# Reordering of the FFN trip schedule around the two seven-product blocks, across the unit lists and all five engine queues

A Trainium2 kernel in raw Bass, reviewed for correctness before it was run.

## The reference

~~~python
import math
import jax, jax.numpy as jnp
from jax import lax
import numpy as np
D_MODEL = 1024
BATCH = 1
SEQ = 256
DEPTH = 2
MIX_A = 512
SGU_GROUPS = 4
SGU_DG = MIX_A // SGU_GROUPS
CHUNK = 128
N_Q_HEADS = 8
N_KV_HEADS = 2
HEAD_DIM = 64
GQ = N_Q_HEADS // N_KV_HEADS
MIX_B = N_Q_HEADS * HEAD_DIM
MIX_WIDTH = MIX_A + MIX_B
WINDOW = 128
BLOCK = 128
N_BUCKETS = 32
MAX_DISTANCE = 128
D_FF = 2816
IN_COLS = 2 * MIX_A + MIX_B + 2 * N_KV_HEADS * HEAD_DIM
EPS = 1e-6
NEG_INF = -1e30
kernel_name = "hybrid_sgu_swa_macaron_encoder"
def _rmsnorm(x, g):
    x32 = x.astype(jnp.float32)
    inv = lax.rsqrt(jnp.mean(x32 * x32, axis=-1, keepdims=True) + EPS)
    return (x32 * inv).astype(x.dtype) * g
def _swiglu(h, w_in, w_out):
    gu = h @ w_in
    gate, up = jnp.split(gu, 2, axis=-1)
    return (jax.nn.silu(gate) * up) @ w_out
def _t5_bucket(rel):
    nb = N_BUCKETS // 2
    ret = (rel > 0).astype(np.int32) * nb
    n = np.abs(rel)
    max_exact = nb // 2
    large = max_exact + (np.log(np.maximum(n, 1).astype(np.float32) / max_exact)
                         / math.log(MAX_DISTANCE / max_exact) * (nb - max_exact)).astype(np.int32)
    large = np.minimum(large, nb - 1)
    return ret + np.where(n < max_exact, n, large).astype(np.int32)
def _spatial_gating(a_proj, norm_g, w_s, b_s):
    B, S, _ = a_proj.shape
    z = jax.nn.gelu(a_proj)
    u, v = jnp.split(z, 2, axis=-1)
    v = _rmsnorm(v.reshape(B, S, SGU_GROUPS, SGU_DG), norm_g.reshape(SGU_GROUPS, SGU_DG))
    vc = v.reshape(B, S // CHUNK, CHUNK, SGU_GROUPS, SGU_DG)
    s = jnp.einsum('gpq,bcqgd->bcpgd', w_s, vc) + b_s.T[:, :, None]
    return u * s.reshape(B, S, MIX_A)
def _windowed_gqa(q, k, v, q_g, k_g, sink, rel_bias):
    B, S, _ = q.shape
    nB = S // BLOCK
    q = _rmsnorm(q.reshape(B, S, N_Q_HEADS, HEAD_DIM), q_g)
    k = _rmsnorm(k.reshape(B, S, N_KV_HEADS, HEAD_DIM), k_g)
    v = v.reshape(B, S, N_KV_HEADS, HEAD_DIM)
    pad = ((0, 0), (BLOCK, BLOCK), (0, 0), (0, 0))
    kp = jnp.pad(k, pad).reshape(B, nB + 2, BLOCK, N_KV_HEADS, HEAD_DIM)
    vp = jnp.pad(v, pad).reshape(B, nB + 2, BLOCK, N_KV_HEADS, HEAD_DIM)
    kw = jnp.concatenate([kp[:, :-2], kp[:, 1:-1], kp[:, 2:]], axis=2)
    vw = jnp.concatenate([vp[:, :-2], vp[:, 1:-1], vp[:, 2:]], axis=2)
    qb = q.reshape(B, nB, BLOCK, N_KV_HEADS, GQ, HEAD_DIM)
    s = jnp.einsum('bnqhgd,bnkhd->bnhgqk', qb, kw).astype(jnp.float32) * (HEAD_DIM ** -0.5)
    rel = np.arange(3 * BLOCK)[None, :] - BLOCK - np.arange(BLOCK)[:, None]
    bias = rel_bias[_t5_bucket(rel)]
    bias = jnp.transpose(bias, (2, 0, 1)).reshape(N_KV_HEADS, GQ, BLOCK, 3 * BLOCK).astype(jnp.float32)
    key_pos = np.arange(nB)[:, None] * BLOCK + np.arange(3 * BLOCK)[None, :] - BLOCK
    valid = (np.abs(rel) <= WINDOW)[None] & ((key_pos >= 0) & (key_pos < S))[:, None, :]
    s = jnp.where(jnp.asarray(valid)[None, :, None, None], s + bias, NEG_INF)
    sink_l = sink.astype(jnp.float32).reshape(N_KV_HEADS, GQ)[None, None, :, :, None, None]
    m = jnp.maximum(jnp.max(s, axis=-1, keepdims=True), sink_l)
    p = jnp.exp(s - m)
    p = p / (jnp.sum(p, axis=-1, keepdims=True) + jnp.exp(sink_l - m))
    o = jnp.einsum('bnhgqk,bnkhd->bnqhgd', p.astype(vw.dtype), vw)
    return o.reshape(B, S, MIX_B)
def setup_inputs(seed: int = 0) -> dict:
    key = jax.random.key(seed)
    ks = jax.random.split(key, 20)
    f = jnp.float32
    nrm = lambda k, shape, scale: jax.random.normal(k, shape, f) * scale
    gain = lambda k, shape: 1.0 + 0.05 * jax.random.normal(k, shape, f)
    return {
        "x": jax.random.normal(ks[0], (BATCH, SEQ, D_MODEL), f),
        "ffn1_norm": gain(ks[1], (DEPTH, D_MODEL)),
        "ffn1_w_in": nrm(ks[2], (DEPTH, D_MODEL, 2 * D_FF), D_MODEL ** -0.5),
        "ffn1_w_out": nrm(ks[3], (DEPTH, D_FF, D_MODEL), D_FF ** -0.5),
        "mix_norm": gain(ks[4], (DEPTH, D_MODEL)),
        "w_mix_in": nrm(ks[5], (DEPTH, D_MODEL, IN_COLS), D_MODEL ** -0.5),
        "sgu_norm": gain(ks[6], (DEPTH, MIX_A)),
        "sgu_w": nrm(ks[7], (DEPTH, SGU_GROUPS, CHUNK, CHUNK), 0.5 * CHUNK ** -0.5),
        "sgu_b": gain(ks[8], (DEPTH, SGU_GROUPS, CHUNK)),
        "q_norm": gain(ks[9], (DEPTH, HEAD_DIM)),
        "k_norm": gain(ks[10], (DEPTH, HEAD_DIM)),
        "sink": nrm(ks[11], (DEPTH, N_Q_HEADS), 0.5),
        "rel_bias": nrm(ks[12], (N_BUCKETS, N_Q_HEADS), 0.5),
        "w_mix_out": nrm(ks[13], (DEPTH, MIX_WIDTH, D_MODEL), MIX_WIDTH ** -0.5),
        "ffn2_norm": gain(ks[14], (DEPTH, D_MODEL)),
        "ffn2_w_in": nrm(ks[15], (DEPTH, D_MODEL, 2 * D_FF), D_MODEL ** -0.5),
        "ffn2_w_out": nrm(ks[16], (DEPTH, D_FF, D_MODEL), D_FF ** -0.5),
    }
def reference(x, ffn1_norm, ffn1_w_in, ffn1_w_out, mix_norm, w_mix_in, sgu_norm, sgu_w, sgu_b,
              q_norm, k_norm, sink, rel_bias, w_mix_out, ffn2_norm, ffn2_w_in, ffn2_w_out):
    for l in range(DEPTH):
        x = x + 0.5 * _swiglu(_rmsnorm(x, ffn1_norm[l]), ffn1_w_in[l], ffn1_w_out[l])
        h = _rmsnorm(x, mix_norm[l])
        p = h @ w_mix_in[l]
        a_proj = p[..., :2 * MIX_A]
        q = p[..., 2 * MIX_A:2 * MIX_A + MIX_B]
        kv_w = N_KV_HEADS * HEAD_DIM
        k = p[..., 2 * MIX_A + MIX_B:2 * MIX_A + MIX_B + kv_w]
        v = p[..., 2 * MIX_A + MIX_B + kv_w:]
        out_a = _spatial_gating(a_proj, sgu_norm[l], sgu_w[l], sgu_b[l])
        out_b = _windowed_gqa(q, k, v, q_norm[l], k_norm[l], sink[l], rel_bias)
        x = x + jnp.concatenate([out_a, out_b], axis=-1) @ w_mix_out[l]
        x = x + 0.5 * _swiglu(_rmsnorm(x, ffn2_norm[l]), ffn2_w_in[l], ffn2_w_out[l])
    return x
_drawn_inputs = setup_inputs
def setup_inputs(seed=0):
    import zlib
    import numpy as np
    out = dict(_drawn_inputs(seed))
    spreads = {}
    factors = {'sgu_norm': 3.929, 'q_norm': 8.0, 'k_norm': 8.0, 'sink': 8.0}
    for name, (base, spread) in spreads.items():
        noise = np.random.default_rng([zlib.crc32(name.encode()), seed]).standard_normal(out[name].shape)
        drawn = base * np.exp(spread * noise) if base else spread * noise
        out[name] = __import__('jax').numpy.asarray(drawn.astype(out[name].dtype))
    for name, factor in factors.items():
        out[name] = (out[name] * factor).astype(out[name].dtype)
    return out
~~~

## The kernel before

This version passed the check below.

Parts that the change does not touch are left out, as marked.

~~~python
from contextlib import ExitStack
import numpy as np
import concourse.bass as bass
from concourse import mybir
F32 = mybir.dt.float32
F32R = mybir.dt.float32r
BF16 = mybir.dt.bfloat16
ACT = mybir.ActivationFunctionType
ALU = mybir.AluOpType
AX_X = mybir.AxisListType.X
P = 128
EPS = 1e-6
NEG_INF = -1e30
WINDOW = 128
N_BUCKETS = 32
MAX_DISTANCE = 128
SLOTS = 5
RAW = 5
UNIT = 2048
FC = 256
OUT_TILES = (4, 6, 0, 2)
QUADS = (3, 7)
SINGLES = (0, 1, 2, 5, 6, 9, 10)
TERMS = ("B11", "T1", "T2", "T3", "B22", "B21", "T4")
FIRST_OUT = {3: 1, 7: 4}
MIX = ("KV", "Q0", "Q1", "V0", "V1", "U0", "U1", "M0", "M1", "M2", "M3")
LAYERS = 2
def quad_of(c):
    return {3: 3, 4: 3, 7: 7, 8: 7}.get(c)
def stage_made(s):
    def inner(c):
        return [(s, "in", c, 0), (s, "in", c, 1)]
    def quad(c):
        term = {n: (s, "sum", c, n) for n in TERMS}
        return [term["B11"], (s, "out", FIRST_OUT[c]), term["T1"], (s, "in", c + 2, 0), term["T2"], (s, "out", c - 1), term["T3"],
                (s, "in", c + 2, 1), term["B22"], term["B21"], term["T4"], (s, "in", c + 3, 0), (s, "out", c + 2),
                (s, "in", c + 3, 1), (s, "out", c)]
    return [*inner(0), *inner(1), (s, "out", 0), *inner(2), *quad(3), *quad(7), (s, "out", 8), (s, "out", 10)]
def stage_used(s):
    made = stage_made(s)
    if s > 0:
        made.remove((s, "out", 0))
        made.insert(made.index((s, "in", 2, 0)) + 1, (s, "out", 0))
    return made
def whole(stage):
    out = []
    for L in range(LAYERS):
        out += stage(2 * L) + [(2 * L, "mix", n) for n in MIX] + stage(2 * L + 1)
    return out
MADE, USED = whole(stage_made), whole(stage_used)
NTH_MADE = {u: i for i, u in enumerate(MADE)}
NTH_USED = {u: i for i, u in enumerate(USED)}
def loads_of(u):
    if u[1] != "sum":
        return [u]
    return [(u[0], "sum", u[2], n) for n in {"B11": ("B11",), "T1": ("B12",), "T2": ("B22",), "B21": ("B21",)}.get(u[3], ())]
LAST_READ = {"B11": "T4", "B12": "T3", "B21": "T4", "B22": "B22"}
def freed_by(load):
# ... lines 59 to 70 left out
RAW_SLOT, RAW_BEFORE, RAW_COUNT = places()
RAW_OF = {"B11": "B11", "B21": "B21", "B22": "B22", "T1": "B11", "T2": "B11", "T4": "B11", "T3": "B12"}
HT_SLOT = {0: 0, 1: 1, 2: 0, 5: 1, 3: 0, 4: 1, 6: 0, 9: 1, 7: 0, 8: 1, 10: 0}
HT_BEFORE = {5: 1, 6: 3, 9: 4, 3: 5, 7: 9}
# ... lines 75 to 88 left out
SILU_ORDER = counts(lambda s: both((0, 1, 2, 5, 3, 6, 9, 7, 10)))
H_ORDER = SILU_ORDER
HT_ORDER = H_ORDER
HT_PSUM_ORDER = counts(lambda s: [(c, t) for c in (0, 10) if not by_trip(s, c) for t in range(2)])
TRIP_ORDER = counts(lambda s: [(c,) for c in (0, 1, 2, 5, 3, 6, 9, 7) if by_trip(s, c)])
TRIP_B_ORDER = counts(lambda s: [(c,) for c in QUADS])
GU_ORDER = counts(lambda s: [(c,) for c in SINGLES])
ADD_ORDER = counts(lambda s: [(c, n) for c in QUADS for n in ("T1", "T2", "T3", "T4")])
SNAP_ORDER = counts(lambda s: [(c, n) for c in QUADS for n in ("s1", "s2", "s3")])
SUM_ORDER = counts(lambda s: [(c, n) for c in QUADS for n in ("up1", "up0", "gate0")])
# ... lines 99 to 122 left out
FILLS = ["k0", "k1", "q0", "q1", "p0a", "p0b", "p1a", "p1b", "p2a", "p2b", "p3a", "p3b"]
ROW_HALVES = (slice(0, 64), slice(64, 128))
BY_ACT = [n for n in FILLS if not n.endswith("b")]
BY_DVE = [n for n in FILLS if n.endswith("b") or n[0] in "kq"]
PROJ = ["KV", "Q", "V", "U"]
TAKEN = ["KV0", "KV1", "Q0", "Q1", "V0", "V1", "U0", "U1"]
NORMED = ["K0", "K1", "Q0", "Q1", "V0", "V1"]
def encoder(nc, x, ffn1_norm, ffn1_w_in, ffn1_w_out, mix_norm, w_mix_in, sgu_norm, sgu_w, sgu_b,
            q_norm, k_norm, sink, rel_bias, w_mix_out, ffn2_norm, ffn2_w_in, ffn2_w_out, out):
    _, S, D = x.shape
    DEPTH = ffn1_w_in.shape[0]
    DFF = ffn1_w_out.shape[1]
    NCH = DFF // FC
    MIX_A = sgu_norm.shape[1]
    NG = sgu_w.shape[1]
    HD = q_norm.shape[1]
    NH = sink.shape[1]
    KT = D // P
# ... lines 141 to 147 left out
    RELS = 2 * S - 1
    COPIES = 16
    x_rows = nc.dram_tensor("x_rows", (2, P, D // 2), F32, kind="Internal").ap()
    h_rows = nc.dram_tensor("h_rows", (P, 2 * FC), F32, kind="Internal").ap()
    g_rows = nc.dram_tensor("g_rows", (P, 2 * FC), F32, kind="Internal").ap()
    a_rows = nc.dram_tensor("a_rows", (DEPTH, 2, P, MIX_A), F32, kind="Internal").ap()
    bias_rows = nc.dram_tensor("bias_rows", (NH, COPIES, RELS), F32, kind="Internal").ap()
    with ExitStack() as ctx:
        def sb(name, shape, dt=F32):
            return ctx.enter_context(nc.sbuf_tensor(name, shape, dt))
        def bank(name):
            return ctx.enter_context(nc.psum_tensor(name, [P, 512], F32))
        def sem(name):
            return ctx.enter_context(nc.semaphore(name))
# ... lines 162 to 177 left out
        x_turns = xgs[1]
        s1, s2, s3 = xgs[0][:, 0, :], xgs[0][:, 1, :], xgs[1][:, 0, :]
        xc = sb("xc", [P, 2, 4, MIX_A], F32R)
        bias = xc[:, :, :, :].rearrange("p a b n -> p (a b n)").bitcast(F32)[:, 0:NH * 3 * P].rearrange(
# ... lines 182 to 201 left out
        NROW = 60
# ... lines 203 to 205 left out
        G_Q, G_K, G_B = 3 * KT, 3 * KT + 1, 3 * KT + 2
# ... lines 207 to 219 left out
        U = [bank("U0"), bank("U1")]
        TR = [bank("TR0"), bank("TR1")]
        BANKS = {0: U, 1: TR, 2: U, 5: U, 6: [U[1], TR[1]], 9: [U[1], TR[1]], 10: [TR[1], U[0]]}
        QUAD_BANKS = {3: (TR[0], U[0], TR[1]), 7: (TR[0], U[1], U[0])}
        acc = [[bank("C0"), bank("C1")], [bank("D0"), bank("D1")]]
        C0, C1 = acc[0]
        PROJ_BANK = {"KV0": U[0], "KV1": U[1], "Q0": C0, "Q1": C1, "V0": U[0], "V1": U[1],
                     "U0": acc[1][0], "U1": U[0]}
        PV, SG = acc[1][1], U[1]
        HT = {0: [C1, acc[1][1]], 10: [TR[0], U[1]]}
# ... lines 230 to 249 left out
        silu_done = sem("silu_done")
        h_done = sem("h_done")
        h_turned = sem("h_turned")
        h_stored = sem("h_stored")
# ... lines 254 to 330 left out
        def _(sp):
# ... lines 332 to 335 left out
            def load(u, parts):
                dst = free(u)
                for d, src in parts(dst):
                    sp.dma_start(d, src).then_inc(unit_loaded[RAW_SLOT[u]], 16)
            def load_in(s, c, u):
                def parts(dst):
                    d = dst.rearrange("p (k g n) -> p k g n", k=4, g=2)
                    for g in range(2):
                        yield d[:, :, g, :], w_in[s % 2][s // 2, :, 4 * u:4 * u + 4, g * DFF + c * FC:g * DFF + (c + 1) * FC]
                load((s, "in", c, u), parts)
            def load_block(s, c, name):
                def parts(dst):
                    d = dst.rearrange("p (k n) -> p k n", k=4)
# ... lines 349 to 352 left out
            def load_first(L, u, parts=(0, 1)):
# ... lines 354 to 357 left out
                for part in parts:
                    done, ks = (first_loaded[u], unit_loaded[RAW_SLOT[unit]])[part], slice(2 * part, 2 * part + 2)
                    for g in range(2):
                        sp.dma_start(d[:, ks, g, :], w_in[0][L, :, 4 * u + 2 * part:4 * u + 2 * part + 2,
                                                             g * DFF:g * DFF + FC]).then_inc(done, 16)
            def load_out(s, c):
                def parts(dst):
                    for kk in range(2):
# ... lines 366 to 383 left out
            def load_a(L, t):
                sp.wait_ge(a_stored, L * 32 + 16 * (t + 1))
                for j in range(4):
                    src = bass.AP(a_rows.tensor, (2 * L + t) * P * MIX_A + j * P,
                                  [[MIX_A, 32], [32 * MIX_A, 4], [1, P]])
                    sp.dma_start(gv[32 * j:32 * j + 32, t, :].rearrange("p (i n) -> p i n", i=4), src
                                 ).then_inc(a_loaded[t], 16)
            def store_h(s, c):
                sp.wait_ge(h_turned, TRIP_ORDER[s, c])
                sp.dma_start(h_rows, h_turns).then_inc(h_stored, 16)
            def load_h(s, c):
                sp.wait_ge(h_stored, 16 * TRIP_ORDER[s, c])
                for g in range(4):
                    src = bass.AP(h_rows.tensor, g * P, [[2 * FC, 32], [32 * 2 * FC, 4], [1, P]])
                    sp.dma_start(h_cols[32 * g:32 * g + 32, :].rearrange("p (i n) -> p i n", i=4), src
                                 ).then_inc(h_loaded, 16)
            def store_g(s, c):
                sp.wait_ge(g_turned, TRIP_B_ORDER[s, c])
                sp.dma_start(g_rows, g_turns).then_inc(g_stored, 16)
# ... lines 403 to 418 left out
            def ffn_weights(s, after):
                def inner(c):
                    load_in(s, c, 0)
                    load_in(s, c, 1)
                inner(1)
                load_out(s, 0)
                if s > 0:
                    load_in(s, 2, 0)
                    trip_of_x(s - 1)
                    load_in(s, 2, 1)
                else:
                    inner(2)
                load_block(s, 3, "B11")
                load_out(s, 1)
                if by_trip(s, 0):
                    store_h(s, 0)
                load_block(s, 3, "B12")
                if by_trip(s, 0):
                    load_h(s, 0)
                load_in(s, 5, 0)
                store_h(s, 1)
                load_block(s, 3, "B22")
                load_h(s, 1)
                load_out(s, 2)
                store_h(s, 2)
                load_in(s, 5, 1)
                load_h(s, 2)
                load_block(s, 3, "B21")
                load_in(s, 6, 0)
                load_out(s, 5)
                load_in(s, 6, 1)
                load_out(s, 3)
                store_h(s, 5)
                load_block(s, 7, "B11")
                load_h(s, 5)
                load_out(s, 4)
                store_g(s, 3)
                load_block(s, 7, "B12")
                store_h(s, 3)
                load_g(s, 3)
                load_h(s, 3)
                load_in(s, 9, 0)
                load_block(s, 7, "B22")
                load_out(s, 6)
                store_h(s, 6)
                load_in(s, 9, 1)
                load_h(s, 6)
                load_block(s, 7, "B21")
                load_in(s, 10, 0)
                load_out(s, 9)
                load_in(s, 10, 1)
                load_out(s, 7)
                store_h(s, 9)
                load_out(s, 8)
                load_h(s, 9)
                load_out(s, 10)
                store_g(s, 7)
                store_h(s, 7)
                load_g(s, 7)
                load_h(s, 7)
                if after is not None:
                    after()
            sp.dma_start(xs[:, 0, :], x_tiles[0]).then_inc(x_loaded[0], 16)
            load_first(0, 0)
            load_first(0, 1, (0,))
            sp.dma_start(xs[:, 1, :], x_tiles[1]).then_inc(x_loaded[1], 16)
            load_first(0, 1, (1,))
            for L in range(DEPTH):
                ffn_weights(2 * L, lambda: load_mix(L, "KV", 3 * MIX_A, 4 * HD, 0))
                for name, col in (("Q", 2 * MIX_A), ("V", MIX_A), ("U", 0)):
                    for u in range(2):
                        load_mix(L, f"{name}{u}", col, MIX_A, 4 * u)
                for i in range(3):
                    load_mix_out(L, i)
# ... lines 493 to 495 left out
                store_a(L, 1)
                load_in(2 * L + 1, 0, 0)
                load_a(L, 1)
                load_in(2 * L + 1, 0, 1)
                ffn_weights(2 * L + 1, (lambda: load_first(L + 1, 0)) if L < DEPTH - 1 else None)
                if L < DEPTH - 1:
# ... lines 502 to 510 left out
        def _(pool):
# ... lines 512 to 546 left out
            for a, z, b in runs_of_buckets():
                last = pool.tensor_copy(brow[:, zero + a:zero + z], rb[:, b:b + 1].to_broadcast([NH, z - a]))
            step(last)
            pool.wait_ge(units_used, n_used((0, "out", 1)))
            pool.dma_start(bias_rows, brow.unsqueeze(1).to_broadcast([NH, COPIES, RELS])).then_inc(bias_stored, 16)
            for L in range(DEPTH):
                s = 2 * L
                if L == 0:
                    pool.wait_ge(bias_stored, 16)
                for j, u in enumerate([(s, "sum", 3, "B11"), (s, "sum", 3, "T2"), (s, "in", 5, 0), (s, "in", 6, 0)]):
                    pool.wait_ge(units_used, n_used(u))
                    pool.dma_start(ws[32 * j:32 * j + 32, :, :].rearrange("a g (i b) -> a (g i) b", b=32),
                                   sgu_w[L].rearrange("g (i a) q -> a (g i) q", a=32)[:, :, 32 * j:32 * j + 32]
                                   ).then_inc(mix_params, 16)
                pool.dma_start(sgain[:, :], sgu_norm[bass.ds(L, 1), :].partition_broadcast(P)[:, 0, :]).then_inc(mix_params, 16)
                pool.dma_start(sinks[:, :], sink[bass.ds(L, 1), :].partition_broadcast(P)[:, 0, :]).then_inc(mix_params, 16)
                for i, u in enumerate([(s, "sum", 7, "B22"), (s, "sum", 7, "B21"), (s, "sum", 7, "T4"), (s, "in", 10, 0),
                                       (s, "out", 9), (s, "in", 10, 1), (s, "out", 7), (s, "out", 8)]):
                    pool.wait_ge(units_used, n_used(u))
                    src = bass.AP(bias_rows.tensor, P - 1 - COPIES * i, [[RELS - 1, COPIES], [COPIES * RELS, NH], [1, 3 * P]])
                    pool.dma_start(bias[COPIES * i:COPIES * (i + 1), :, :], src).then_inc(bias_loaded, 16)
                inverse_rms(L, 1, 0)
                inverse_rms(L, 1, 1)
                for t in range(2):
                    norm(L, f"K{t}", 2 * t, 2, HD)
                for t in range(2):
                    norm(L, f"Q{t}", 4 + 8 * t, NH, HD)
                for t in range(2):
                    norm(L, f"V{t}", 20 + 4 * t, NG, P)
                inverse_rms(L, 2, 0)
                inverse_rms(L, 2, 1)
                if L < DEPTH - 1:
                    inverse_rms(L, 3, 0)
                    inverse_rms(L, 3, 1)
        @block.scalar
        def _(act):
# ... lines 583 to 601 left out
            def split_rest(L, p):
# ... lines 603 to 605 left out
                act.activation(w_hi[:, slot_of(u), UNIT // 2:], raw[:, raw_of(u), UNIT // 2:], ACT.Copy).then_inc(hi_ready, 1)
            def silu(s, c, t):
                if t == 0:
                    act.wait_ge(gu_ready, GU_ORDER[s, c])
# ... lines 610 to 613 left out
                if c == 1:
                    act.wait_ge(h_done, H_ORDER[s, 0, t])
                act.activation(gate[:, t, :], BANKS[c][t][:, 0:FC], ACT.Silu, scale=inv[:, t:t + 1]).then_inc(silu_done, 1)
            def silu_pair(s, c, t):
                if t == 0:
                    act.wait_ge(sums_added, SUM_ORDER[s, c, "gate0"])
                    act.activation(s1, s1, ACT.Silu, scale=inv[:, 0:1]).then_inc(silu_done, 1)
                else:
                    act.wait_ge(units_used, n_used((s, "sum", c, "T4")))
                    act.wait_ge(h_done, H_ORDER[s, c + 2, 1])
                    act.activation(gate_pair, QUAD_BANKS[c][0][:, :], ACT.Silu, scale=inv[:, 1:2]).then_inc(silu_done, 1)
            def copy_sum(s, c, name):
                to, after = {"s1": (s1, "B11"), "s2": (s2, "T2"), "s3": (s3, "T3")}[name]
                act.wait_ge(units_used, n_used((s, "sum", c, after)))
                act.activation(to, QUAD_BANKS[c][0][:, :], ACT.Copy).then_inc(sums_copied, 1)
# ... lines 629 to 632 left out
            def take_hT(s, c, t):
# ... lines 634 to 636 left out
                act.activation(hT_hi[:, 0, :, t * P:(t + 1) * P],
                               HT[c][t][:, 0:FC].rearrange("p (k n) -> p k n", k=2), ACT.Copy).then_inc(hT_hi_done, 1)
            def round_h(s, c):
                act.wait_ge(h_loaded, 64 * TRIP_ORDER[s, c])
                if c in HT_BEFORE:
# ... lines 642 to 672 left out
            def ffn(L, f, after):
# ... lines 674 to 681 left out
                if s == 0:
                    silu(s, 0, 0)
                    sum_squares(0, -1, 1)
                    silu(s, 0, 1)
                    made(1, 1)
                    out(0)
                else:
# ... lines 689 to 692 left out
                    made(1, 1)
                    silu(s, 0, 0)
                    take_xT_back(L, 2 * f)
                    out(0)
                    silu(s, 0, 1)
                if not by_trip(s, 0):
                    take_hT(s, 0, 0)
                    take_hT(s, 0, 1)
                made(2, 0)
                silu(s, 1, 0)
                silu(s, 1, 1)
                if by_trip(s, 0):
                    round_h(s, 0)
                made(2, 1)
                term(3, "B11")
                round_h(s, 1)
                out(1)
                x_hi(s)
                term(3, "T1")
                silu(s, 2, 0)
                made(5, 0)
                silu(s, 2, 1)
                term(3, "T2")
                copy_sum(s, 3, "s1")
                out(2)
                round_h(s, 2)
                term(3, "T3")
                made(5, 1)
                term(3, "B22")
                copy_sum(s, 3, "s2")
                term(3, "B21")
                copy_sum(s, 3, "s3")
                term(3, "T4")
                made(6, 0)
                silu(s, 5, 0)
                out(5)
                silu(s, 5, 1)
                made(6, 1)
                silu_pair(s, 3, 0)
                out(3)
                silu_pair(s, 3, 1)
                term(7, "B11")
                round_h(s, 5)
                out(4)
                term(7, "T1")
                round_pair(s, 3, 0)
                round_pair(s, 3, 1)
                silu(s, 6, 0)
                made(9, 0)
                silu(s, 6, 1)
                term(7, "T2")
                copy_sum(s, 7, "s1")
                out(6)
                round_h(s, 6)
                term(7, "T3")
                made(9, 1)
                term(7, "B22")
                copy_sum(s, 7, "s2")
                term(7, "B21")
                copy_sum(s, 7, "s3")
                term(7, "T4")
                made(10, 0)
                silu(s, 9, 0)
                out(9)
                silu(s, 9, 1)
                made(10, 1)
                silu_pair(s, 7, 0)
                out(7)
                silu_pair(s, 7, 1)
                out(8)
                round_h(s, 9)
                out(10)
                round_pair(s, 7, 0)
                round_pair(s, 7, 1)
                silu(s, 10, 0)
                if after is not None:
                    split(after[0])
                elif L < DEPTH - 1:
                    split_first(L + 1, 0)
                    split_rest(L + 1, 0)
                silu(s, 10, 1)
                take_hT(s, 10, 0)
                if after is not None:
                    split(after[1])
                elif L < DEPTH - 1:
                    split_first(L + 1, 1)
                    split_rest(L + 1, 1)
                take_hT(s, 10, 1)
                if after is None and L == DEPTH - 1:
                    act.wait_ge(x_new, n_x_new(L, 2, 1, 1) + 1)
                    act.dma_start(out_tiles[1][:, 768:1024], xs[:, 1, 768:1024]).then_inc(stored, 16)
                    return
# ... lines 785 to 896 left out
        def _(dve):
# ... lines 898 to 916 left out
            def add_term(s, c, name):
                to, other = {"T1": ("B11", "B12"), "T2": ("B11", "B22"), "T3": ("B12", "B22"), "T4": ("B11", "B21")}[name]
                r, n = landed((s, "sum", c, other))
                dve.wait_ge(unit_loaded[r], n)
                if name == "T3":
                    r, n = landed((s, "sum", c, to))
                    dve.wait_ge(unit_loaded[r], n)
                a, b = [raw[:, RAW_SLOT[s, "sum", c, x_], :] for x_ in (to, other)]
                dve.tensor_tensor(a, a, b, ALU.add).then_inc(terms_added, 1)
            def multiply(s, c, t):
                dve.wait_ge(silu_done, SILU_ORDER[s, c, t])
                up, silu_ = BANKS[c][t][:, FC:2 * FC], gate[:, t, :]
                if not by_trip(s, c):
                    dve.scalar_tensor_tensor(out=h[:, t, :], in0=up, scalar=0.5, in1=silu_, op0=ALU.mult, op1=ALU.mult
                                             ).then_inc(h_done, 1)
                    return
                for kk in range(2):
                    to = h_blocks.rearrange("p (g t k n) -> p t k g n", g=4, t=2, k=2)[:, t, kk, :, :]
                    last = dve.scalar_tensor_tensor(out=to, in0=up[:, kk * P:(kk + 1) * P].rearrange("p (g n) -> p g n", g=4),
                                                    scalar=0.5,
                                                    in1=silu_[:, kk * P:(kk + 1) * P].rearrange("p (g n) -> p g n", g=4),
                                                    op0=ALU.mult, op1=ALU.mult)
                last.then_inc(h_done, 1)
            def add_gate(s, c):
                dve.wait_ge(sums_copied, SNAP_ORDER[s, c, "s1"])
                dve.wait_ge(units_used, n_used((s, "sum", c, "B21")))
                dve.tensor_tensor(s1, s1, QUAD_BANKS[c][1][:, :], ALU.add).then_inc(sums_added, 1)
            def add_up(s, c, t):
                to, name, after = (s2, "s2", "B22") if t == 0 else (s3, "s3", "T3")
                dve.wait_ge(sums_copied, SNAP_ORDER[s, c, name])
                dve.wait_ge(units_used, n_used((s, "sum", c, after)))
                dve.tensor_tensor(to, to, QUAD_BANKS[c][2][:, :], ALU.add).then_inc(sums_added, 1)
            def multiply_pair(s, c, t):
# ... lines 950 to 953 left out
                else:
                    dve.wait_ge(g_turned, TRIP_B_ORDER[s, c])
                up, silu_ = (s2, s1) if t == 0 else (s3, gate_pair)
                for k in range(4):
                    cols = slice(k * P, (k + 1) * P)
                    last = dve.scalar_tensor_tensor(out=h_blocks.rearrange("p (g k n) -> p k g n", g=4, k=4)[:, k, :, :],
                                                    in0=up[:, cols].rearrange("p (g n) -> p g n", g=4), scalar=-0.5,
                                                    in1=silu_[:, cols].rearrange("p (g n) -> p g n", g=4),
                                                    op0=ALU.mult, op1=ALU.mult)
                last.then_inc(h_done, 1)
            def turn_h(s, c):
                dve.wait_ge(h_done, H_ORDER[s, c, 1])
                dve.transpose(h_turns, h_blocks).then_inc(h_turned, 1)
            def turn_g(s, c):
                dve.wait_ge(h_done, H_ORDER[s, c, 0])
                dve.transpose(g_turns, h_blocks).then_inc(g_turned, 1)
            def rest_h(s, c):
# ... lines 971 to 1070 left out
            def ffn(L, f, after):
# ... lines 1072 to 1079 left out
                if s == 0:
                    multiply(s, 0, 0)
                    multiply(s, 0, 1)
                    made(1, 1)
                    out(0)
                else:
                    made(1, 1)
                    take_xT_back(L, 2 * f)
                    multiply(s, 0, 0)
                    out(0)
                    multiply(s, 0, 1)
                if by_trip(s, 0):
                    turn_h(s, 0)
# ... lines 1093 to 1100 left out
                else:
                    dve.wait_ge(h_turned, TRIP_ORDER[s, 0])
                multiply(s, 1, 0)
                multiply(s, 1, 1)
                if by_trip(s, 0):
                    rest_h(s, 0)
                turn_h(s, 1)
                made(2, 1)
                combine_x(s)
                term(3, "B11")
                add_term(s, 3, "T1")
                rest_h(s, 1)
                out(1)
                rest_x(s)
                multiply(s, 2, 0)
                term(3, "T1")
                add_term(s, 3, "T2")
                multiply(s, 2, 1)
                turn_h(s, 2)
                made(5, 0)
                term(3, "T2")
                add_term(s, 3, "T3")
                out(2)
                rest_h(s, 2)
                term(3, "T3")
                add_term(s, 3, "T4")
                made(5, 1)
                term(3, "B22")
                term(3, "B21")
                add_up(s, 3, 1)
                term(3, "T4")
                made(6, 0)
                multiply(s, 5, 0)
                out(5)
                multiply(s, 5, 1)
                turn_h(s, 5)
                add_up(s, 3, 0)
                made(6, 1)
                add_gate(s, 3)
                multiply_pair(s, 3, 0)
                turn_g(s, 3)
                out(3)
                multiply_pair(s, 3, 1)
                term(7, "B11")
                rest_h(s, 5)
                turn_h(s, 3)
                add_term(s, 7, "T1")
                out(4)
                term(7, "T1")
                add_term(s, 7, "T2")
                rest_pair(s, 3, 0)
                rest_pair(s, 3, 1)
                multiply(s, 6, 0)
                made(9, 0)
                multiply(s, 6, 1)
                turn_h(s, 6)
                term(7, "T2")
                add_term(s, 7, "T3")
                out(6)
                rest_h(s, 6)
                term(7, "T3")
                add_term(s, 7, "T4")
                made(9, 1)
                term(7, "B22")
                term(7, "B21")
                add_up(s, 7, 1)
                term(7, "T4")
                made(10, 0)
                multiply(s, 9, 0)
                out(9)
                multiply(s, 9, 1)
                turn_h(s, 9)
                add_up(s, 7, 0)
                made(10, 1)
                add_gate(s, 7)
                multiply_pair(s, 7, 0)
                turn_g(s, 7)
                out(7)
                multiply_pair(s, 7, 1)
                out(8)
                rest_h(s, 9)
                turn_h(s, 7)
                if f == 0:
                    layer_gains(L)
                out(10)
                rest_pair(s, 7, 0)
                rest_pair(s, 7, 1)
                multiply(s, 10, 0)
                if after is not None:
                    split(after[0])
                elif L < DEPTH - 1:
                    split_first(L + 1, 0)
                    split_rest(L + 1, 0)
                multiply(s, 10, 1)
                take_hT(s, 10, 0)
                if after is not None:
                    split(after[1])
                elif L < DEPTH - 1:
                    split_first(L + 1, 1)
                    split_rest(L + 1, 1)
                take_hT(s, 10, 1)
                residual(L, 2 * f, 0)
                if after is None:
                    if L < DEPTH - 1:
                        take_xT(L, 3, 0)
# ... lines 1206 to 1367 left out
        def _(pe):
# ... lines 1369 to 1402 left out
            def term_product(s, c, name, bank_):
                u = (s, "sum", c, name)
                j = {"T1": 0, "T3": 1, "T2": 2, "B22": 3}.get(name)
                split_ready(u)
                for k in range(4):
                    if j is None:
                        kx, t = {"B11": (k, 0), "B21": (4 + k, 0), "T4": (4 + k, 1)}[name]
                        x_hi, x_lo = xT_hi[:, kx, t * P:(t + 1) * P], xT_lo[:, kx, t * P:(t + 1) * P]
                    else:
                        x_hi, x_lo = [xc[:, i, j, k * P:(k + 1) * P] for i in range(2)]
                    opened = name not in ("B11", "B21", "T1")
                    last = products([bank_], x_hi, x_lo, slot_of(u), [slice(k * 512, (k + 1) * 512)],
                                    k == 0 and not opened, k == 3, opened)
# ... lines 1416 to 1487 left out
            def ffn(L, f):
                s = 2 * L + f
                def enter(c, t, u):
                    last = project((s, "in", c, u), t, u, BANKS[c][t][:, :], 2 * FC)
                    if t == 0 and u == 1:
                        last.then_inc(gu_ready, 1)
                def enter_entry(t, u):
                    pe.wait_ge(xT_lo_done, n_tran(L, 2 * f, t, u))
                    enter(0, t, u)
                def transpose_h(c, t):
                    pe.wait_ge(h_done, H_ORDER[s, c, t])
                    for kk in range(2):
                        last = pe.transpose(HT[c][t][:, kk * P:(kk + 1) * P], h[:, t, kk * P:(kk + 1) * P], ident[:, :])
                    last.then_inc(hT_psum, 1)
                def leave(c, t, last_of_all=False):
                    if quad_of(c):
                        pe.wait_ge(hT_lo_done, HT_ORDER[s, quad_of(c), t])
                    else:
                        pe.wait_ge(hT_lo_done, HT_ORDER[s, c, 1 if by_trip(s, c) else t])
                    cols, i = slice(t * P, (t + 1) * P), HT_SLOT[c]
                    last = sum_out((s, "out", c), t, lambda kk: hT_hi[:, i, kk, cols], lambda kk: hT_lo[:, i, kk, cols],
                                   c == 0, last_of_all or c == 10, t == 1)
                    if t == 0 and c == 10:
                        last.then_inc(acc_ready, 1)
                def leave_both(c):
                    leave(c, 0)
                    leave(c, 1)
                def quad(c):
                    a, b, d = [x_[:, :] for x_ in QUAD_BANKS[c]]
                    term_product(s, c, "B11", a)
                    leave_both(FIRST_OUT[c])
                    if c == 3:
                        pe.wait_ge(h_done, H_ORDER[s, 1, 1])
                    else:
                        pe.wait_ge(sums_added, SUM_ORDER[s, 3, "gate0"])
                    pe.wait_ge(xc_lo_done, 4 * s + 1)
                    term_product(s, c, "T1", d)
                    for t in range(2):
                        pe.wait_ge(h_done, H_ORDER[s, c - 1, t])
                        enter(c + 2, t, 0)
                    pe.wait_ge(sums_copied, SNAP_ORDER[s, c, "s1"])
                    pe.wait_ge(xc_lo_done, 4 * s + 3)
                    term_product(s, c, "T2", a)
                    leave_both(c - 1)
                    pe.wait_ge(sums_copied, SNAP_ORDER[s, c, "s2"])
                    term_product(s, c, "T3", a)
                    enter(c + 2, 0, 1)
                    enter(c + 2, 1, 1)
                    pe.wait_ge(sums_added, SUM_ORDER[s, c, "up1"])
                    pe.wait_ge(xc_lo_done, 4 * s + 4)
                    term_product(s, c, "B22", d)
                    pe.wait_ge(h_done, H_ORDER[s, c + 2, 0])
                    term_product(s, c, "B21", b)
                    pe.wait_ge(sums_copied, SNAP_ORDER[s, c, "s3"])
                    term_product(s, c, "T4", a)
                    pe.wait_ge(h_done, H_ORDER[s, c + 2, 1])
                    enter(c + 3, 0, 0)
                    pe.wait_ge(sums_added, SUM_ORDER[s, c, "up0"])
                    enter(c + 3, 1, 0)
                    leave_both(c + 2)
                    enter(c + 3, 0, 1)
                    enter(c + 3, 1, 1)
                if s == 0:
                    enter_first()
                    enter(1, 0, 0)
                    enter(1, 1, 0)
                    transpose_h(0, 0)
                    transpose_h(0, 1)
                    enter(1, 0, 1)
                    other_rows()
                    enter(1, 1, 1)
                    pe.wait_ge(gain_taken, 2)
                    leave(0, 0)
                    leave(0, 1)
                    for t in range(2):
                        pe.wait_ge(h_done, H_ORDER[s, 0, t])
                        enter(2, t, 0)
                else:
                    enter_entry(0, 0)
                    enter_entry(0, 1)
                    enter(1, 0, 0)
                    enter(1, 0, 1)
                    enter_entry(1, 0)
                    enter_entry(1, 1)
                    enter(1, 1, 0)
                    enter(1, 1, 1)
                    for t in range(2):
                        pe.wait_ge(h_done, H_ORDER[s, 0, t])
                        enter(2, t, 0)
                    leave(0, 0)
                    leave(0, 1)
                enter(2, 0, 1)
                enter(2, 1, 1)
                pe.wait_ge(h_done, H_ORDER[s, 1, 0])
                quad(3)
                leave_both(3)
                pe.wait_ge(silu_done, SILU_ORDER[s, 3, 1])
                quad(7)
                leave(7, 0)
                transpose_h(10, 0)
                leave(7, 1)
                transpose_h(10, 1)
                leave(8, 0)
                leave(10, 0)
                leave(8, 1, f == 1 and L == DEPTH - 1)
                pe.wait_ge(x_new, n_x_new(L, 2 * f, 0, 1))
                pe.wait_ge(hT_lo_done, HT_ORDER[s, 10, 1])
                if f == 1:
                    if L < DEPTH - 1:
                        transpose_x(L, 3, 0)
                else:
                    transpose_x(L, 1, 0)
                final = (s, "out", 10)
# ... lines 1601 to 1635 left out
            def probs_T(L, r):
                pe.wait_ge(probs_normed, L * 4 + (r + 1))
                first = FILLS.index(f"p{r}a")
                to = [TR[(first + part) % 2] for part in range(2)]
                for before in FILLS[first - 2:first]:
                    if before in BY_DVE:
                        pe.wait_ge(tr_dve, n_of(L, BY_DVE, before))
# ... lines 1643 to 1761 left out
_INS = ["x", "ffn1_norm", "ffn1_w_in", "ffn1_w_out", "mix_norm", "w_mix_in", "sgu_norm", "sgu_w", "sgu_b",
        "q_norm", "k_norm", "sink", "rel_bias", "w_mix_out", "ffn2_norm", "ffn2_w_in", "ffn2_w_out"]
def kernel(**inputs):
# ... lines 1765 to 1770 left out
    for name in _INS:
        a = _np.ascontiguousarray(inputs[name])
        arrays[f"in_{name}_dram"] = a
        args.append(nc.dram_tensor(f"in_{name}_dram", a.shape, _mybir.dt.from_np(a.dtype), kind="ExternalInput").ap())
    args.append(nc.dram_tensor("out_0_dram", arrays["in_x_dram"].shape, _mybir.dt.float32, kind="ExternalOutput").ap())
# ... lines 1776 to 1779 left out
~~~

## The change

Trips 6 and 10 now run as whole units straight after T4, outputs 5 and 9 follow them, and output 3 joins outputs 4 and 6 as fillers of quad 7. A `FILLERS` table replaces `FIRST_OUT`. The SP loads, the Pool bias loads, the ACT and DVE split, silu and multiply sequences, and the PE program are rearranged to the same order, so that the tensor engine waits less on the DRAM round trips that transpose h.

~~~diff
--- before.py
+++ after.py
@@ -21,9 +21,10 @@
 OUT_TILES = (4, 6, 0, 2)
 QUADS = (3, 7)
 SINGLES = (0, 1, 2, 5, 6, 9, 10)
 TERMS = ("B11", "T1", "T2", "T3", "B22", "B21", "T4")
-FIRST_OUT = {3: 1, 7: 4}
+FILLERS = {3: (("out", 1), ("in", 5, 0), ("out", 2), (("in", 5, 1),)),
+           7: (("out", 3), ("out", 4), ("in", 9, 0), (("out", 6), ("in", 9, 1)))}
 MIX = ("KV", "Q0", "Q1", "V0", "V1", "U0", "U1", "M0", "M1", "M2", "M3")
 LAYERS = 2
 def quad_of(c):
     return {3: 3, 4: 3, 7: 7, 8: 7}.get(c)
@@ -31,12 +32,13 @@
     def inner(c):
         return [(s, "in", c, 0), (s, "in", c, 1)]
     def quad(c):
         term = {n: (s, "sum", c, n) for n in TERMS}
-        return [term["B11"], (s, "out", FIRST_OUT[c]), term["T1"], (s, "in", c + 2, 0), term["T2"], (s, "out", c - 1), term["T3"],
-                (s, "in", c + 2, 1), term["B22"], term["B21"], term["T4"], (s, "in", c + 3, 0), (s, "out", c + 2),
-                (s, "in", c + 3, 1), (s, "out", c)]
-    return [*inner(0), *inner(1), (s, "out", 0), *inner(2), *quad(3), *quad(7), (s, "out", 8), (s, "out", 10)]
+        first, second, third, fourth = FILLERS[c]
+        return [term["B11"], (s, *first), term["T1"], (s, *second), term["T2"], (s, *third), term["T3"], *[(s, *x) for x in fourth],
+                term["B22"], term["B21"], term["T4"]]
+    return [*inner(0), *inner(1), (s, "out", 0), *inner(2), *quad(3), *inner(6), (s, "out", 5),
+            *quad(7), *inner(10), (s, "out", 9), (s, "out", 7), (s, "out", 8), (s, "out", 10)]
 def stage_used(s):
     made = stage_made(s)
     if s > 0:
         made.remove((s, "out", 0))
@@ -444,36 +446,36 @@
                 load_in(s, 5, 1)
                 load_h(s, 2)
                 load_block(s, 3, "B21")
                 load_in(s, 6, 0)
+                load_in(s, 6, 1)
+                store_h(s, 5)
                 load_out(s, 5)
-                load_in(s, 6, 1)
+                load_h(s, 5)
+                load_block(s, 7, "B11")
+                store_g(s, 3)
                 load_out(s, 3)
-                store_h(s, 5)
-                load_block(s, 7, "B11")
-                load_h(s, 5)
-                load_out(s, 4)
-                store_g(s, 3)
-                load_block(s, 7, "B12")
                 store_h(s, 3)
                 load_g(s, 3)
                 load_h(s, 3)
+                load_block(s, 7, "B12")
+                load_out(s, 4)
+                store_h(s, 6)
+                load_block(s, 7, "B22")
+                load_h(s, 6)
                 load_in(s, 9, 0)
-                load_block(s, 7, "B22")
                 load_out(s, 6)
-                store_h(s, 6)
                 load_in(s, 9, 1)
-                load_h(s, 6)
                 load_block(s, 7, "B21")
                 load_in(s, 10, 0)
+                load_in(s, 10, 1)
                 load_out(s, 9)
-                load_in(s, 10, 1)
+                store_h(s, 9)
                 load_out(s, 7)
-                store_h(s, 9)
+                load_h(s, 9)
                 load_out(s, 8)
-                load_h(s, 9)
+                store_g(s, 7)
                 load_out(s, 10)
-                store_g(s, 7)
                 store_h(s, 7)
                 load_g(s, 7)
                 load_h(s, 7)
                 if after is not None:
@@ -560,9 +562,9 @@
                                    ).then_inc(mix_params, 16)
                 pool.dma_start(sgain[:, :], sgu_norm[bass.ds(L, 1), :].partition_broadcast(P)[:, 0, :]).then_inc(mix_params, 16)
                 pool.dma_start(sinks[:, :], sink[bass.ds(L, 1), :].partition_broadcast(P)[:, 0, :]).then_inc(mix_params, 16)
                 for i, u in enumerate([(s, "sum", 7, "B22"), (s, "sum", 7, "B21"), (s, "sum", 7, "T4"), (s, "in", 10, 0),
-                                       (s, "out", 9), (s, "in", 10, 1), (s, "out", 7), (s, "out", 8)]):
+                                       (s, "in", 10, 1), (s, "out", 9), (s, "out", 7), (s, "out", 8)]):
                     pool.wait_ge(units_used, n_used(u))
                     src = bass.AP(bias_rows.tensor, P - 1 - COPIES * i, [[RELS - 1, COPIES], [COPIES * RELS, NH], [1, 3 * P]])
                     pool.dma_start(bias[COPIES * i:COPIES * (i + 1), :, :], src).then_inc(bias_loaded, 16)
                 inverse_rms(L, 1, 0)
@@ -724,47 +726,47 @@
                 copy_sum(s, 3, "s3")
                 term(3, "T4")
                 made(6, 0)
                 silu(s, 5, 0)
-                out(5)
                 silu(s, 5, 1)
                 made(6, 1)
+                out(5)
                 silu_pair(s, 3, 0)
+                term(7, "B11")
+                silu_pair(s, 3, 1)
+                round_h(s, 5)
                 out(3)
-                silu_pair(s, 3, 1)
-                term(7, "B11")
-                round_h(s, 5)
-                out(4)
+                silu(s, 6, 0)
                 term(7, "T1")
+                silu(s, 6, 1)
                 round_pair(s, 3, 0)
                 round_pair(s, 3, 1)
-                silu(s, 6, 0)
+                out(4)
+                term(7, "T2")
                 made(9, 0)
-                silu(s, 6, 1)
-                term(7, "T2")
+                round_h(s, 6)
+                term(7, "T3")
                 copy_sum(s, 7, "s1")
                 out(6)
-                round_h(s, 6)
-                term(7, "T3")
                 made(9, 1)
+                copy_sum(s, 7, "s2")
                 term(7, "B22")
-                copy_sum(s, 7, "s2")
                 term(7, "B21")
                 copy_sum(s, 7, "s3")
                 term(7, "T4")
                 made(10, 0)
                 silu(s, 9, 0)
-                out(9)
                 silu(s, 9, 1)
                 made(10, 1)
                 silu_pair(s, 7, 0)
+                out(9)
+                silu_pair(s, 7, 1)
                 out(7)
-                silu_pair(s, 7, 1)
+                round_h(s, 9)
                 out(8)
-                round_h(s, 9)
-                out(10)
                 round_pair(s, 7, 0)
                 round_pair(s, 7, 1)
+                out(10)
                 silu(s, 10, 0)
                 if after is not None:
                     split(after[0])
                 elif L < DEPTH - 1:
@@ -1130,62 +1132,62 @@
                 add_up(s, 3, 1)
                 term(3, "T4")
                 made(6, 0)
                 multiply(s, 5, 0)
-                out(5)
                 multiply(s, 5, 1)
                 turn_h(s, 5)
                 add_up(s, 3, 0)
                 made(6, 1)
                 add_gate(s, 3)
+                out(5)
                 multiply_pair(s, 3, 0)
                 turn_g(s, 3)
-                out(3)
+                term(7, "B11")
                 multiply_pair(s, 3, 1)
-                term(7, "B11")
                 rest_h(s, 5)
                 turn_h(s, 3)
                 add_term(s, 7, "T1")
-                out(4)
+                out(3)
                 term(7, "T1")
+                multiply(s, 6, 0)
+                multiply(s, 6, 1)
                 add_term(s, 7, "T2")
                 rest_pair(s, 3, 0)
                 rest_pair(s, 3, 1)
-                multiply(s, 6, 0)
-                made(9, 0)
-                multiply(s, 6, 1)
                 turn_h(s, 6)
+                out(4)
                 term(7, "T2")
                 add_term(s, 7, "T3")
-                out(6)
+                made(9, 0)
                 rest_h(s, 6)
                 term(7, "T3")
+                out(6)
                 add_term(s, 7, "T4")
                 made(9, 1)
                 term(7, "B22")
                 term(7, "B21")
                 add_up(s, 7, 1)
                 term(7, "T4")
                 made(10, 0)
                 multiply(s, 9, 0)
-                out(9)
                 multiply(s, 9, 1)
                 turn_h(s, 9)
                 add_up(s, 7, 0)
                 made(10, 1)
                 add_gate(s, 7)
                 multiply_pair(s, 7, 0)
                 turn_g(s, 7)
-                out(7)
+                out(9)
                 multiply_pair(s, 7, 1)
-                out(8)
                 rest_h(s, 9)
                 turn_h(s, 7)
+                out(7)
                 if f == 0:
                     layer_gains(L)
-                out(10)
+                out(8)
                 rest_pair(s, 7, 0)
                 rest_pair(s, 7, 1)
+                out(10)
                 multiply(s, 10, 0)
                 if after is not None:
                     split(after[0])
                 elif L < DEPTH - 1:
@@ -1511,27 +1513,37 @@
                         last.then_inc(acc_ready, 1)
                 def leave_both(c):
                     leave(c, 0)
                     leave(c, 1)
+                def enter_halves(c, u):
+                    for t in range(2):
+                        pe.wait_ge(h_done, H_ORDER[s, {5: 2, 9: 6}[c], t])
+                        enter(c, t, u)
                 def quad(c):
                     a, b, d = [x_[:, :] for x_ in QUAD_BANKS[c]]
                     term_product(s, c, "B11", a)
-                    leave_both(FIRST_OUT[c])
+                    leave_both({3: 1, 7: 3}[c])
                     if c == 3:
                         pe.wait_ge(h_done, H_ORDER[s, 1, 1])
                     else:
                         pe.wait_ge(sums_added, SUM_ORDER[s, 3, "gate0"])
                     pe.wait_ge(xc_lo_done, 4 * s + 1)
                     term_product(s, c, "T1", d)
-                    for t in range(2):
-                        pe.wait_ge(h_done, H_ORDER[s, c - 1, t])
-                        enter(c + 2, t, 0)
+                    if c == 3:
+                        enter_halves(c + 2, 0)
+                    else:
+                        leave_both(4)
                     pe.wait_ge(sums_copied, SNAP_ORDER[s, c, "s1"])
                     pe.wait_ge(xc_lo_done, 4 * s + 3)
                     term_product(s, c, "T2", a)
-                    leave_both(c - 1)
+                    if c == 3:
+                        leave_both(2)
+                    else:
+                        enter_halves(c + 2, 0)
                     pe.wait_ge(sums_copied, SNAP_ORDER[s, c, "s2"])
                     term_product(s, c, "T3", a)
+                    if c == 7:
+                        leave_both(6)
                     enter(c + 2, 0, 1)
                     enter(c + 2, 1, 1)
                     pe.wait_ge(sums_added, SUM_ORDER[s, c, "up1"])
                     pe.wait_ge(xc_lo_done, 4 * s + 4)
@@ -1543,11 +1555,11 @@
                     pe.wait_ge(h_done, H_ORDER[s, c + 2, 1])
                     enter(c + 3, 0, 0)
                     pe.wait_ge(sums_added, SUM_ORDER[s, c, "up0"])
                     enter(c + 3, 1, 0)
-                    leave_both(c + 2)
                     enter(c + 3, 0, 1)
                     enter(c + 3, 1, 1)
+                    leave_both(c + 2)
                 if s == 0:
                     enter_first()
                     enter(1, 0, 0)
                     enter(1, 1, 0)
@@ -1579,9 +1591,8 @@
                 enter(2, 0, 1)
                 enter(2, 1, 1)
                 pe.wait_ge(h_done, H_ORDER[s, 1, 0])
                 quad(3)
-                leave_both(3)
                 pe.wait_ge(silu_done, SILU_ORDER[s, 3, 1])
                 quad(7)
                 leave(7, 0)
                 transpose_h(10, 0)
~~~

## The check

The check is the build for the chip, then a run in the instruction-level simulator with its race detector on. The run must end, and the outputs must be finite and agree with the reference within bounds. The ways it can end:

A. it passes
B. a data race: two accesses to the same memory (SBUF, PSUM or DRAM) that nothing orders, a PSUM bank conflict among them
C. a semaphore race: a wait that different increments can meet, or an increment or clear that is not ordered with a wait and can change what the wait sees
D. deadlock or hang: instructions wait on each other for ever, whether the build finds the cycle, the simulator stops, or the run times out
E. NaN or inf turns up in an output or on the way
F. wrong values: finite, but they differ from the reference by more than the check allows
G. a read of memory that was never written or still holds another tile's data, or an access out of bounds
H. the build refuses the kernel: no space, an operand or instruction that the hardware rules do not allow, or a check of the builder such as low-precision accumulation
I. the chip stops the program with an error

## The review, before the run

**Unit order (safe).** The new list after T4 of quad 3 is in6.0, in6.1, out5, B11, out3, T1, out4, T2, in9.0, T3, out6, in9.1, B22, B21, T4, in10.0, in10.1, out9, out7, out8, out10. The `made`/`out`/`term` calls on ACT and DVE follow it, as do the PE products. SP's load order matches `loads_of`.

**Slots (safe).** With five weight slots, B11(7) waits for B21(3), T2 for out5, T3 for out3 and in10.0 for out6. All of these come earlier on PE. If `places()` takes the earliest-freed raw slot, B22(7) takes the one out5 leaves and B21(7) the one B12 leaves after T3. Neither forms a cycle.

**Counters (safe).** silu, multiply, rest and turn keep the order 5, 3, 6, 9, 7, 10, so `SILU_ORDER`, `H_ORDER`, `HT_ORDER` and `TRIP_ORDER` still hold. The outputs keep the order 1, 2, 5, 3, 4, 6, 9, 7, 8, 10, so `HT_BEFORE` is still right.

**PSUM (safe).**
- TR0 is reused for B11(7) after `silu_done` of (3,1).
- U0 is reused for T1(7) after "gate0".
- U1 and TR1 are reused for trip 9 after h_done of (6,t), in `enter_halves`.

**Pool (safe).** The `units_used` waits of its bias loads remain in used order. The first is B22(7), the last reader of `xc`, which `bias` overlays.

**h_blocks (safe).** `multiply(s, 6, 0)` now precedes `rest_pair(s, 3, …)`, which used to imply that turn_h(3) had finished. `add_term(s, 7, "T1")` now implies it: it waits for B12(7), which SP issues after store_h(3) has waited on `h_turned`.

**SP against DVE around trip 6 (least trust).** SP now runs, in order:
- `load_block(s, 7, "B12")`
- `load_out(s, 4)`
- `store_h(s, 6)`
- `load_block(s, 7, "B22")`

`store_h` begins with `sp.wait_ge(h_turned, TRIP_ORDER[s, c])`. If trip 0 goes by trip, (s,6) is the sixth h_turned of the stage, otherwise the fifth. Either way, only `turn_h(s, 6)` supplies that increment.

DVE now runs, in order:
- `term(7, "T1")`
- `multiply(s, 6, 0)` and `multiply(s, 6, 1)`
- `add_term(s, 7, "T2")`
- `rest_pair(s, 3, 0)` and `rest_pair(s, 3, 1)`
- `turn_h(s, 6)`

`add_term` for T2 has other = "B22" and executes `dve.wait_ge(unit_loaded[r], n)` for the landing of B22(7). That load sits behind store_h(6) on SP, and store_h(6) waits for a turn_h(6) that sits behind add_term on DVE. Each in-order queue holds what the other needs, and no other engine loads B22 or increments `h_turned`.

The old order issued B22 before store_h(6), so the loop did not exist. The cycle closes in stage 0. ACT then stops at `term(7, "T2")`, and PE stops no later than T2.

**gate against gate_pair (second doubt).** `silu_pair` at t=1 waits for h_done of (c+2,1), which suggests that `gate_pair` is a view of `gate`. ACT now runs silu(6,0) before `term(7, "T1")` and `round_pair(3, …)`. Its visible waits reach DVE only as far as turn_g(3), through store_g(3) ahead of the out3 load.

multiply_pair(3,1), which reads `gate_pair`, comes after that on DVE. If the alias holds and the omitted lines of `silu` add no wait, the write of `gate[:, 0, :]` is unordered with that read. Both execute before the stall, so a detector that stops at once would report this first. silu(6,1) is safe, since it follows T1 on ACT.

**Numerics, shapes, dtypes.** Operands and accumulation flags are unchanged.

**Repair.** Put `load_block(s, 7, "B22")` ahead of `store_h(s, 6)`, or turn_h(6) ahead of add_term T2. Also give silu(6,0) a wait on h_done of (3,1).

Chances: A 1, B 38, C 1, D 56, E 0, F 1, G 1, H 1, I 1.

Forecast: D

## The result

The version failed with a data race.

~~~text
RaceCondition: Single-core race (core 0)
WRITE(small) without proper synchronization with prior op READ(small) which is DVE instruction #80, but this WRITE is only synchronized with DVE instructions through #78.
Prior Instruction I-2441 : DVE TensorScalarPtr wait:S[g_turned]>=1 out=[dt.float32@small_set+512:[[1024, 128], [128, 4], [1, 32]]] in=[dt.float32@sc_set+1024:[[2048, 128], [1, 128]], -0.5, dt.float32@small_set:[[1024, 128], [1, 128]]] op0=AluOpType.mult reverse0=False op1=AluOpType.mult reverse1=False apply_transpose=False is_tensor_scalar_addr=False is_scalar_tensor_tensor=True is_tensor_tensor_scan=False negate_second_output=False 
Current Instruction I-1235 : ACT Activation wait:S[gu_ready]>=5 out=[dt.float32@small_set:[[1024, 128], [1, 256]]] in=[dt.float32@U1_set:[[512, 128], [1, 256]], 0, dt.float32@inv_set:[[2, 128], [1, 1]], 0] func=ActivationFunctionType.Silu  update:S[silu_done]++1
~~~

## The repair

A later version passed the same check. Against the failing version:

~~~diff
--- before.py
+++ after.py
@@ -609,18 +609,20 @@
             def silu(s, c, t):
                 if t == 0:
                     act.wait_ge(gu_ready, GU_ORDER[s, c])
                 else:
                     act.wait_ge(units_used, n_used((s, "in", c, 1)))
                 if c == 0:
                     act.wait_ge(inv_done, n_inv(s // 2, 2 * (s % 2), t))
                 if c == 1:
                     act.wait_ge(h_done, H_ORDER[s, 0, t])
+                if c in (6, 10) and t == 0:
+                    act.wait_ge(h_done, H_ORDER[s, c - 3, 1])
                 act.activation(gate[:, t, :], BANKS[c][t][:, 0:FC], ACT.Silu, scale=inv[:, t:t + 1]).then_inc(silu_done, 1)
             def silu_pair(s, c, t):
                 if t == 0:
                     act.wait_ge(sums_added, SUM_ORDER[s, c, "gate0"])
                     act.activation(s1, s1, ACT.Silu, scale=inv[:, 0:1]).then_inc(silu_done, 1)
                 else:
                     act.wait_ge(units_used, n_used((s, "sum", c, "T4")))
                     act.wait_ge(h_done, H_ORDER[s, c + 2, 1])
                     act.activation(gate_pair, QUAD_BANKS[c][0][:, :], ACT.Silu, scale=inv[:, 1:2]).then_inc(silu_done, 1)
@@ -1144,22 +1146,22 @@
                 term(7, "B11")
                 multiply_pair(s, 3, 1)
                 rest_h(s, 5)
                 turn_h(s, 3)
                 add_term(s, 7, "T1")
                 out(3)
                 term(7, "T1")
                 multiply(s, 6, 0)
                 multiply(s, 6, 1)
-                add_term(s, 7, "T2")
                 rest_pair(s, 3, 0)
                 rest_pair(s, 3, 1)
                 turn_h(s, 6)
+                add_term(s, 7, "T2")
                 out(4)
                 term(7, "T2")
                 add_term(s, 7, "T3")
                 made(9, 0)
                 rest_h(s, 6)
                 term(7, "T3")
                 out(6)
                 add_term(s, 7, "T4")
                 made(9, 1)
~~~

## Which parts matter

Each of these was run through the same check:

- only the part of the repair at lines 618 to 618 (from `act.activation(gate[:, t, :], BANKS[c][t][:, 0:FC], ACT.Silu, scale=in`) of the failing version: deadlocked ("DeadlockException: Deadlock detected! / simulate(): machine quiescent with 11 timeline(s) still parked — deadlock: /   core 0 I-1251: parked on SemWait { wait: SyncWait { sync_type: semaphore, id: 134, ant_name: Some("terms_added"), wait_mode: sem_ge_imm, wait_value: Some(6), wait_reg: None }, receive_overhead_ns: 4 }")
- only the part of the repair at lines 1153 to 1153 (from `add_term(s, 7, "T2")`) of the failing version: failed with a data race, as before
- only the part of the repair at lines 1157 to 1157 (from `out(4)`) of the failing version: failed with a data race, as before
- the repair without its part at lines 618 to 618 (from `act.activation(gate[:, t, :], BANKS[c][t][:, 0:FC], ACT.Silu, scale=in`) of the failing version: failed with a data race, as before
- the repair without its part at lines 1153 to 1153 (from `add_term(s, 7, "T2")`) of the failing version: deadlocked ("DeadlockException: Deadlock detected! / simulate(): machine quiescent with 12 timeline(s) still parked — deadlock: /   core 0 I-1251: parked on SemWait { wait: SyncWait { sync_type: semaphore, id: 134, ant_name: Some("terms_added"), wait_mode: sem_ge_imm, wait_value: Some(6), wait_reg: None }, receive_overhead_ns: 4 }")
- the repair without its part at lines 1157 to 1157 (from `out(4)`) of the failing version: deadlocked ("DeadlockException: Deadlock detected! / simulate(): machine quiescent with 6 timeline(s) still parked — deadlock: /   core 0 I-1251: parked on SemWait { wait: SyncWait { sync_type: semaphore, id: 134, ant_name: Some("terms_added"), wait_mode: sem_ge_imm, wait_value: Some(6), wait_reg: None }, receive_overhead_ns: 4 }")

## Why

Two separate faults came in with the new order. The race is met first, and a deadlock stands behind it.

**Which instructions race.** The current instruction is an ACT Silu. It waits for `gu_ready` >= 5, reads U1 and writes `small_set` from offset 0, 256 wide. `SINGLES` runs 0, 1, 2, 5, 6, so the fifth count is trip 6 of stage 0, and `BANKS[6][0]` is U1. This is `silu(s, 6, 0)` with s = 0, writing `gate[:, 0, :]`.

The prior instruction is a DVE operation with scalar -0.5 that waits for `g_turned` >= 1. In the printed code only `multiply_pair` uses -0.5, and the first `g_turned` of the run belongs to quad 3. Its in1 begins at offset 0 of `small_set` and its output at +512. It is therefore the k = 0 product of `multiply_pair(s, 3, 1)`, reading `gate_pair`. So `gate_pair` and `gate` share bytes, and the write covers the columns that k = 0 and k = 1 read.

**Why nothing orders them.**
- In code order ACT now has `silu_pair(s, 3, 1)`, `round_h(s, 5)`, `out(3)`, `silu(s, 6, 0)`, `term(7, "T1")`.
- DVE has `turn_g(s, 3)`, `term(7, "B11")`, `multiply_pair(s, 3, 1)`, `rest_h(s, 5)`, `turn_h(s, 3)`, `add_term(s, 7, "T1")`.
- On SP, `load_out(s, 3)` follows `store_g(s, 3)`, so `out(3)` ties ACT to DVE as far as `turn_g(s, 3)`. That fits "only synchronized with DVE instructions through #78" if `term(7, "B11")` is #79, a count that the omitted lines leave open.

Before the change, `silu(s, 6, 0)` followed T1 and both `round_pair` calls on ACT. T1's operand comes from an `add_term` that stands after `multiply_pair(s, 3, 1)` on DVE, so the order held without a wait of its own. The move took that cover away.

**The deadlock.**
- SP, in code order: `store_h(s, 6)`, then `load_block(s, 7, "B22")`.
- DVE, in code order: `add_term(s, 7, "T2")`, then `turn_h(s, 6)`.
- `store_h(s, 6)` waits for the `h_turned` count of `turn_h(s, 6)`, while `add_term` waits for B22 to land.

The sixth `terms_added` of stage 0 is T2 of quad 7: four from quad 3, then T1, then T2. The parked wait for value 6 is exactly that count.

**What the repair does.** The new wait on `H_ORDER[s, c - 3, 1]` holds `silu(s, 6, 0)` until the last of the four products of `multiply_pair(s, 3, 1)` has incremented `h_done`. That cures the race. It adds no cycle that stops the run, as the passing version shows: the multiply follows `turn_g(s, 3)` and `term(7, "B11")` on DVE and uses the result of `silu_pair(s, 3, 1)`, which stands earlier on ACT. The whole repair without this wait fails with the race as before, and the wait alone ends in the deadlock.

Moving `add_term(s, 7, "T2")` behind `turn_h(s, 6)` cures the deadlock. Both halves of the move are needed. With the call left in its old place as well, the cycle stays. With the call removed and not put back, the sixth increment never comes. Each of those runs deadlocked at the same wait. Neither half alone touches the race.

**Not settled.** No run separates c == 6 from c == 10 in the new wait. `silu(s, 10, 0)` still follows `round_pair(s, 7, 1)` on ACT, so that half may be redundant.

## On a chip

The race would endanger values on a chip: ACT could overwrite the first 256 columns of `gate_pair` before DVE has read them and so spoil the second row tile of h for quad 3, because the Trainium skill's "Trainium Architecture — The Big Picture" says that engines run in parallel, ordered only by semaphores, and calls unsynchronised access to the same memory a real hazard. The SP and DVE cycle behind it would hang there too, which rests on the code; nothing was run on a chip.

## The review in hindsight

The review found both faults, both cures and their order, yet forecast D where the result is B. Its own sentence, "Both execute before the stall, so a detector that stops at once would report this first", already answered what fails first.

It gave D more weight while it kept the alias conditional: "If the alias holds and the omitted lines of `silu` add no wait". The omitted lines are no fault of the review, and the wait that it cited for the alias is strong evidence. In `silu_pair` at t = 1, ACT waits for `H_ORDER[s, c + 2, 1]` before it writes `gate_pair`. That count comes from the multiply that reads `gate[:, 1, :]`. With separate buffers the Silu would have no visible reason to wait for that reader.

The old ACT order was a second sign, since it kept `silu(s, 6, 0)` behind T1 and both `round_pair` calls.

The deadlock analysis was right: the run with only the new wait, and the run of the repair that keeps the `add_term` call in its old place as well, park on `terms_added` at 6. The `silu` wait it proposed matches the repair, and so does its second way to break the cycle. Its first way, issuing B22 before `store_h(s, 6)`, was not run.

## What to carry to other kernels

When calls are reordered within an engine's queue, list for each moved write the last reader of those bytes on every other engine, and name the wait that still orders the two. A buffer may have been protected only by an unrelated call that used to stand earlier in the queue. Then check each pair of in-order queues for a load placed behind a store that waits for work placed behind that load's consumer. When two faults are found, ask whose instructions execute first: here the check reported the race and not the deadlock behind it.
